# A change to a kernel

A Trainium2 kernel in raw Bass. Each change is traced through the code before it is run; then its result is given, and at the end why.

## The inputs

From the reference program:

~~~python
D_MODEL = 1024
BATCH = 1
SEQ = 512
DEPTH = 1
PLE_DIM = 256
MLA_HEADS = 4
QK_NOPE_DIM = 128
QK_ROPE_DIM = 64
QK_HEAD_DIM = QK_NOPE_DIM + QK_ROPE_DIM
V_HEAD_DIM = 128
Q_LORA_RANK = 256
KV_LORA_RANK = 128
ROPE_THETA = 10000.0
MLA_WIDTH = MLA_HEADS * V_HEAD_DIM
Q_BLOCK = 128
MLSTM_HEADS = 4
MLSTM_HEAD_DIM = 128
MLSTM_WIDTH = MLSTM_HEADS * MLSTM_HEAD_DIM
CONV_WIDTH = 4
CHUNK = 64
D_MIX = MLA_WIDTH + MLSTM_WIDTH
IN_SIZES = (Q_LORA_RANK, KV_LORA_RANK, QK_ROPE_DIM, MLSTM_WIDTH, MLSTM_WIDTH, MLSTM_WIDTH, MLSTM_WIDTH, MLSTM_HEADS, MLSTM_HEADS)
D_IN = sum(IN_SIZES)
D_FF = ((8 * D_MODEL + 3 * 256 - 1) // (3 * 256)) * 256
EPS = 1e-6
DIFF_HEADS = 4
DIFF_HEAD_DIM = 64
DIFF_WIDTH = DIFF_HEADS * 2 * DIFF_HEAD_DIM
FOX_HEADS = 8
FOX_HEAD_DIM = 64
FOX_WIDTH = FOX_HEADS * FOX_HEAD_DIM
MIX_WIDTH = DIFF_WIDTH + FOX_WIDTH
IN_COLS = 3 * DIFF_WIDTH + 3 * FOX_WIDTH + FOX_HEADS
D_FF_2 = 4 * D_MODEL
N_BUCKETS = 32
MAX_DISTANCE = 128
NEG = -1e30
def setup_inputs(seed=0):
    out = dict(first_inputs(seed))
    for name, value in second_inputs(seed + 1).items():
        if name != "x":
            out[name + "_2"] = value
    return out
def setup_inputs(seed=0):
    import zlib
    import numpy as np
    out = dict(_drawn_inputs(seed))
    spreads = {}
    factors = {'q_norm': 4.841,
     'kv_norm': 2.756,
     'conv_b': 14.835,
     'gate_bias_i': 200.0,
     'b_f_2': 48.032,
     'lam_q1_2': 200.0,
     'lam_k1_2': 4.229,
     'lam_q2_2': 120.336,
     'lam_k2_2': 21.592,
     'subln_g_2': 2.743,
     'mlstm_norm': 5.226}
    for name, (base, spread) in spreads.items():
        noise = np.random.default_rng([zlib.crc32(name.encode()), seed]).standard_normal(out[name].shape)
        drawn = base * np.exp(spread * noise) if base else spread * noise
        out[name] = __import__('jax').numpy.asarray(drawn.astype(out[name].dtype))
    for name, factor in factors.items():
        out[name] = (out[name] * factor).astype(out[name].dtype)
    return out
~~~

## The kernel

This version passes the check below. Parts that the changes do not touch are left out, as marked.

~~~python
import math
from contextlib import ExitStack
import numpy as np
import concourse.bass as bass
from concourse import mybir
F32 = mybir.dt.float32
F32R = mybir.dt.float32r
I32 = mybir.dt.int32
ALU = mybir.AluOpType
ACT = mybir.ActivationFunctionType
AXIS_X = mybir.AxisListType.X
P = 128
S = 512
ST = S // P
# ... lines 15 to 18 left out
Q_RANK, KV_RANK, ROPE, NOPE, MLA_V, MLA_H = 256, 128, 64, 128, 128, 4
ML_H, ML_D, ML_W, TAPS = 4, 128, 512, 4
# ... lines 21 to 30 left out
DF_H, DF_D, FX_H, FX_D = 4, 64, 8, 64
# ... lines 32 to 95 left out
EARLY, LATE = slice(0, S // 2), slice(S // 2, S)
PARTS = (EARLY, LATE)
def token_tiles(name):
    return range(ST // 2, ST) if name.endswith("_b") else range(ST // 2) if name in HALVED else range(ST)
Y0 = {"attn_post": 0, "attn_post_b": KD, "ffn_post": 2 * KD, "post_2": 3 * KD, "post_2_b": 4 * KD, "mlp_post_2": 5 * KD, "mlp_post_2_b": 6 * KD}
H0 = {"attn_post": 0, "attn_post_b": KD, "ffn_post": 2 * KD, "ple": 3 * KD, "post_2": 4 * KD, "post_2_b": 5 * KD, "mlp_post_2": 6 * KD}
U0 = [0, KD, 3 * KD, 4 * KD, 5 * KD]
SPLITS = ([f"mv{t}" for t in range(ST)] + ["kpe0", "kpe1", "r"] + CONV[0:2] + ["cq0", "cq1", "ckv"] + CONV[2:]
          + ["qpe0"] + [f"v{t}" for t in range(ST)] + ["kn0", "qn0", "kn1", "qn1", "qpe1", "kn2", "kn3", "qn2", "qn3"] + ["p0", "p1"]
          + ["dq0", "dk0"] + [f"bias{h}" for h in range(4)] + [f"dv{t}" for t in range(ST)]
          + ["dq1", "dk1", "dq2", "dk2", "dq3", "dk3", "fq0", "fk0", "fq1", "fk1"]
          + ["ncum"] + [f"fv{t}" for t in range(ST)] + ["fq2", "fk2", "fq3", "fk3"])
SPLIT_NO = {name: n for n, name in enumerate(SPLITS)}
ATTN = ["ml", "mla", "df", "fx"]
PASSES = {"first": ("ml", "mla"), "df": ("df",), "fx": ("fx",)}
HEADS = {"ml": ML_H, "mla": MLA_H, "df": DF_H, "fx": FX_H}
# ... lines 112 to 118 left out
        v -= HEADS[a] * ST
def halves(key, *steps):
    return {step: (key, n * KD // 2, (n + 1) * KD // 2) for n, step in enumerate(steps)}
def quarters(key, first):
# ... lines 123 to 135 stand in the diff
                   | {ML_STAT: ("mlstat", 0, KD)} | {ML_SPREAD + h: (f"mlnorm{h}", 0, KD) for h in range(ML_H)}
                   | {32: ("out1_0", 4, 6), 33: ("out1_0", 6, 8), 34: ("out1_1", 4, 6), 35: ("out1_1", 6, 8)}),
         "df": (halves("dk1", 0, 1) | halves("dq2", 2, 3) | halves("dk2", 4, 5) | halves("dq3", 6, 7) | halves("dk3", 8, 9)
                | halves("fq0", 10, 11) | halves("fk0", 12, 13) | halves("gates2", 14, 15) | halves("fq1", 16, 17) | halves("fk1", 18, 19)),
# ... lines 140 to 146 stand in the diff
    return f[0] if f and f[1] == 0 else None
def fill_ended(a, step):
    f = FILLS[a].get(step)
    return f[0] if f and f[2] == (KD // 2 if f[0][:2] == "oa" else KD) else None
# ... lines 151 to 166 left out
MIX_HI, MIX_LO, SET = 0, 8, 16
# ... lines 168 to 172 left out
POS, TURNS = 15, 7
SIN, COS = POS, TURNS
# ... lines 175 to 183 left out
def head_rows(j):
    return slice(j * HALF, (j + 1) * HALF)
# ... lines 186 to 191 left out
PROB, MO, TMP, SSUM, SQ, RSTD, NTILES = 0, 4, 8, 10, 11, 13, 14
PT_BANKS, STAT_BANK = (3, 4), 7
# ... lines 194 to 201 left out
def at_head(a, step, lag):
    first = 0
    for other in PASSES[a] if a in PASSES else PASSES["first"]:
        if other == a:
            break
        first += HEADS[other]
    h = (step - lag) // ST - first
    return h if step >= lag and (step - lag) % ST == 0 and 0 <= h < HEADS[a] else None
def ml_products(i):
    first = S // 2 if i < ST // 2 else 0
    return slice(first, first + (i + 1) * P)
def first_turn(it):
    return isinstance(it, int) and it == 0
def plan_psum(sem):
    uses, freed = {}, {}
    def use(key, bank, full, free, turns=1, step=0):
        uses[key] = (bank, freed.get(bank), full)
        freed[bank] = (free[0], free[1] + (turns - 1) * step)
    def slab(name, n=0):
        return (sem.slab_used, SLAB0[name] + n + 1)
    def split(name):
        return (sem.operand_lo, SPLIT_NO[name] + 1)
    def stat(name, used, value, bank_of=STAT_BANK):
# ... lines 225 to 227 left out
    def fill(key):
        if key[:2] == "oa":
            m = int(key[2])
            filled = (sem.slab_used, SLAB0["out2a"] + m // 2 + 1) if m % 2 else (sem.part_ready, m // 2 + 1)
            use(key, STAT_BANK, filled, (sem.part_kept, m + 1))
        elif key == "gates2":
            use(key, STAT_BANK, slab(key), (sem.forget_in, 1))
# ... lines 235 to 241 stand in the diff
            h = int(key[6])
            filled = (sem.spread_ready, NORM_NO["ml"] + 1) if h == ML_H - 1 else (sem.ml_spread, h + 1)
            use(("spread", f"ml{h}"), STAT_BANK, filled, (sem.head_normed, h + 1))
        else:
            use(key, STAT_BANK, slab(key), (sem.projected, PROJECTED.index(key) + 1))
    def attention(g):
        for step in range(units_of(g) + LAG_TAIL):
# ... lines 249 to 273 left out
    for t in range(ST):
        use(f"mv{t}", t, slab("mv", 3), split(f"mv{t}"))
    stat("attn_pre", sem.rstd_copied, 1)
    use("rg", 4, slab("rg"), (sem.rope_read, 1))
# ... lines 278 to 287 left out
    use("bias", STAT_BANK, (sem.bias_ready, 1), (sem.bias_row, 1))
# ... lines 289 to 320 left out
    use(("stat", "df"), STAT_BANK, (sem.stat_ready, n + 1), (sem.root_done, n + 1))
    for t in range(ST):
        use(f"fv{t}", (3, 4, 6, 5)[t], slab("fv", 3), split(f"fv{t}"))
    for h in range(DF_H):
        filled = (sem.spread_ready, n + 1) if h == DF_H - 1 else (sem.df_spread, h + 1)
        use(("spread", f"df{h}"), DF_SPREAD_BANKS[h], filled, (sem.head_normed, ML_H + h + 1))
    attention("fx")
    for m in range(KD // 2):
        filled = (sem.slab_used, used_by(OUT2B, m // 2)) if m % 2 else (sem.rest_ready, m // 2 + 1)
        use(("ob", m, 0), m % 2, filled, (sem.out_summed, m + 1))
    for m in range(KD // 2, KD):
        use(("ob", m, 0), (2, 3, 6, 4)[m - KD // 2], (sem.rest_ready, m - KD // 2 + 3), (sem.out_summed, m + 1))
    for m in range(KD // 2, KD):
        filled = (sem.slab_used, used_by(OUT2B, m // 2)) if m % 2 else (sem.rest_ready, m // 2 + 5)
        use(("ob", m, 1), (5, 2, 3, 6)[m - KD // 2], filled, (sem.out_summed, m + 5))
# ... lines 336 to 355 left out
class Semaphores:
    def __init__(self, new):
# ... lines 358 to 394 left out
        self.operand_lo = new("operand_lo")
# ... lines 396 to 410 left out
        self.rank_copied = new("rank_copied")
        self.rank_scaled = new("rank_scaled")
        self.pos_loaded = new("pos_loaded")
        self.angle_reduced = new("angle_reduced")
# ... lines 415 to 420 stand in the diff
        self.up_scaled = new("up_scaled")
        self.hidden_scaled = new("hidden_scaled")
        self.hidden_hi = new("hidden_hi")
        self.hidden_lo = new("hidden_lo")
# ... lines 425 to 464 left out
def build(nc, xT, pT_in, pos_in, cols_in, square_in, onehot_in, relb_in, stream, out):
    scratch = nc.dram_tensor("bias_rows", [DF_H, S], F32, kind="Internal").ap()
    with ExitStack() as ctx:
# ... lines 468 to 475 left out
        early = nc.alloc_sbuf_tensor_at("early", [P, SET, S], F32, offset=arena_at + -arena_at % 32)
        kept = early[:, MIX_HI + 4:MIX_HI + 4 + DF_H]
        tiles_at = nc.sbuf_base
        tiles = sb("tiles", [P, NTILES, S], F32)
# ... lines 480 to 499 left out
        def t(n):
            return tiles[:, n]
# ... lines 502 to 505 left out
        sem = Semaphores(lambda name: ctx.enter_context(nc.semaphore(name)))
# ... lines 507 to 513 left out
        def full(eng, key, it=0, step=0):
            b, _, (filled, value) = uses[key]
            eng.wait_ge(filled, at(value, it, step))
            return bank[b]
# ... lines 518 to 555 left out
        def _(sp):
# ... lines 557 to 574 left out
            def twice(h):
                sp.wait_ge(sem.operand_lo, SPLIT_NO[f"dk{h}"] + 1)
                for j in range(2):
                    own, other = head_rows(j), head_rows(1 - j)
                    for tile in (df_tiles(h)["k"][j], df_tiles(h)["low"][j]):
                        sp.dma_start(arena[other, tile].bitcast(F32), arena[own, tile].bitcast(F32)).then_inc(key_twice[h], 16)
            def fox_query(p):
                sp.wait_ge(sem.operand_hi, SPLIT_NO[f"fq{p}"] + 1)
                for j in range(2):
                    own = head_rows(j)
                    sp.dma_start(arena[own, FX_TILES[p]["one"][j]].bitcast(F32), arena[own, FX_TILES[p]["q"][j]].bitcast(F32)).then_inc(fox_query_set[p], 16)
            def fox_key(p):
                sp.wait_ge(sem.operand_hi, SPLIT_NO[f"fk{p}"] + 1)
                for j in range(2):
                    own, other = head_rows(j), head_rows(1 - j)
                    sp.dma_start(arena[other, FX_TILES[p]["k"][j]].bitcast(F32), arena[own, FX_TILES[p]["k"][j]].bitcast(F32)).then_inc(fox_key_set[p], 16)
            def fox_rows():
                sp.wait_ge(sem.operand_lo, SPLIT_NO["ncum"] + 1)
                for h in range(FX_H):
                    other = head_rows(1 - h % 2)
                    sp.dma_start(arena[other, FX_TILES[h // 2]["low"][h % 2]].bitcast(F32), forget_rows[other, :].bitcast(F32)).then_inc(fox_rows_set[h], 16)
# ... lines 596 to 624 left out
        def _(pool):
# ... lines 626 to 628 left out
            def sum_of_squares(name):
                for k in range(1, KD):
                    pool.wait_ge(sem.sq_done, SQ0[name] + k + 1)
                    if k > 1:
                        pool.wait_ge(sem.ssum_done, ADD0[name] + k - 1)
                    nc.gpsimd.tensor_tensor(t(SSUM), t(SSUM), t(SQ + k % 2), ALU.add).then_inc(sem.ssum_done, 1)
            sum_of_squares("attn_pre")
            pool.dma_start(early[:, POS].bitcast(I32), pos_in.partition_broadcast(P)).then_inc(sem.pos_loaded, 16)
# ... lines 637 to 642 stand in the diff
            for k in range(1, KD):
                pool.wait_ge(sem.sq_done, SQ0["pre_2"] + k + 1)
                if k > 1:
                    pool.wait_ge(sem.ssum_done, ADD0["pre_2"] + k - 1)
                nc.gpsimd.tensor_tensor(t(PROB), t(PROB), t(k), ALU.add).then_inc(sem.ssum_done, 1)
# ... lines 648 to 652 left out
            def picked(p):
                pool.wait_ge(sem.operand_hi, SPLIT_NO[f"fq{p}"] + 1)
                for j in range(2):
                    other = head_rows(1 - j)
                    last = copy(arena[other, FX_TILES[p]["one"][j]], col("pick", 2 * p + j)[other].to_broadcast([HALF, S]))
# ... lines 658 to 660 left out
            for name, part_ in (("mlp_post_2", EARLY), ("mlp_post_2_b", LATE)):
                for k in BY_POOL:
                    pool.wait_ge(sem.y_scaled, Y0[name] + k + 1)
                    nc.gpsimd.tensor_tensor(h_sb[:, k, part_], h_sb[:, k, part_], tiles[:, k, part_], ALU.add).then_inc(sem.pool_added, 1)
            pool.wait_ge(sem.bias_loaded, 16)
        @block.tensor
        def _(pe):
# ... lines 668 to 686 left out
            def pair(hi, lo, rows=slice(0, P), cols_=slice(0, S)):
# ... lines 688 to 1007 left out
            pe.wait_ge(sem.operand_lo, SPLIT_NO["p1"] + 1)
# ... lines 1009 to 1169 left out
        def _(act):
            def slab_hi(s, it=0, step=0):
# ... lines 1172 to 1177 left out
                nc.scalar.activation(w_hi[:, s % 2], raw[:, s % 2], ACT.Copy).then_inc(sem.slab_hi, 1)
            def out_hi(slabs, m):
# ... lines 1180 to 1182 left out
                nc.scalar.activation(w_hi[:, out_slot(slabs, m)], raw[:, s % 2], ACT.Copy).then_inc(sem.slab_hi, 1)
            def aside_hi(s):
                act.wait_ge(slab_loaded[s % 2], (s // 2 + 1) * 16)
                nc.scalar.activation(aside(s, 0), raw[:, s % 2], ACT.Copy).then_inc(sem.slab_hi, 1)
            def operand_hi(name, dst, src, scale=1.0):
                nc.scalar.activation(dst, src, ACT.Copy, scale=scale).then_inc(sem.operand_hi, 1)
            def stacked_hi(name, pair_, src, scale=1.0):
                for j in range(2):
                    own = head_rows(j)
                    ins = nc.scalar.activation(arena[own, pair_[j]], src[own, :], ACT.Copy, scale=scale)
                ins.then_inc(sem.operand_hi, 1)
            def root(name, width, eps="eps"):
                i = token_tiles(name)
                own = slice(i[0], i[-1] + 1)
                o = full(act, ("stat", name))
                nc.scalar.activation(roots[:, RSTD0[name], own], o[:, own], ACT.Sqrt, scale=1.0 / width, bias=col(eps)).then_inc(sem.root_done, 1)
# ... lines 1199 to 1209 left out
            def pre_hi(r, ready, s, norm=None, gain=None, also=None):
                hi = arena if r == 2 else u_hi
                for k in range(KD):
# ... lines 1213 to 1215 left out
                    nc.scalar.activation(hi[:, k], h_sb[:, k], ACT.Copy, scale=col(gain, k) if gain else 1.0).then_inc(sem.u_hi, 1)
# ... lines 1217 to 1222 left out
            def pre_hi_by_parts(r, name, norm, gain, between):
                for c, part_ in enumerate(PARTS):
                    for k in range(KD):
                        act.wait_ge(sem.h_done, H0[name] + c * KD + k + 1)
                        nc.scalar.activation(u_hi[:, k, part_], h_sb[:, k, part_], ACT.Copy, scale=col(gain, k)).then_inc(sem.u_hi, 1)
# ... lines 1228 to 1230 left out
            def rows_of_factors(name):
                nc.scalar.activation(t(RSTD), full(act, ("spread", name))[:, :], ACT.Copy).then_inc(sem.rstd_copied, 1)
# ... lines 1233 to 1237 left out
            def attention(g, softmax, head, filled=None, convert=None):
                units, unit0 = units_of(g), UNIT0[PASSES[g][0]]
                for step in range(units + LAG_TAIL):
# ... lines 1241 to 1254 left out
                    if 0 <= v < units:
# ... lines 1256 to 1260 left out
                        nc.scalar.activation(transposed(0, v % ST), by_key_tile(o, w), ACT.Copy).then_inc(sem.pT_hi, 1)
# ... lines 1262 to 1299 left out
            nc.scalar.activation(early[:, COS], early[:, TURNS], ACT.Sin, scale=-1.0, bias=col("half_pi")).then_inc(sem.rope_tables, 1)
            def rank_square(n):
                act.wait_ge(sem.rank_copied, n + 1)
                nc.scalar.activation(early[:, RANK_SQ[n]], early[:, RANK_RAW[n]], ACT.Square).then_inc(sem.sq_done, 1)
# ... lines 1304 to 1306 left out
            act.wait_ge(sem.rope_added, 1)
            for n in range(2):
                operand_hi(f"kpe{n}", arena[n * ROPE:(n + 1) * ROPE, A_KPE_H], tiles[0:ROPE, TMP])
# ... lines 1310 to 1325 left out
            for i, name in enumerate(DENSE):
# ... lines 1327 to 1337 left out
                if n == 6:
                    o = full(act, "gate_cols")
                    half = ML_H * ST
                    nc.scalar.activation(neg_m[:, :], o[:, 0:half], ACT.Copy, scale=-1.0)
                    nc.scalar.activation(exp_m[:, :], o[:, half:2 * half], ACT.Copy, scale=-1.0).then_inc(sem.gate_cols_done, 1)
                    nc.scalar.activation(bias_rows, full(act, "bias")[0:DF_H, :], ACT.Copy).then_inc(sem.bias_row, 1)
                if n >= 2:
                    act.wait_ge(sem.operand_lo, SPLIT_NO[CONV[n - 2]] + 1)
# ... lines 1346 to 1350 left out
                if n == 2:
                    for k, name in enumerate(("cq0", "cq1", "ckv")):
                        act.wait_ge(sem.rank_scaled, k + 1)
                        operand_hi(name, ar(RANK[k]), early[:, RANK_RAW[k]])
            convolved(7)
# ... lines 1356 to 1362 stand in the diff
                elif key[:2] == "qn":
                    operand_hi(key, ar(QH + int(key[2])), full(act, key)[:, :], MLA_SCALE)
                elif key == "mlstat":
                    out_gates(2, 3)
# ... lines 1367 to 1376 left out
            def plain_head(a, rows):
                def run(step):
                    h = at_head(a, step, LAG_HEAD)
                    if h is not None:
                        r, tile = rows(h)
                        nc.scalar.activation(arena[r, MIX_HI + tile], full(act, ("ctx", a, h))[r, :], ACT.Copy).then_inc(sem.mix_hi, 1)
                return run
            mla_head = plain_head("mla", lambda h: (slice(0, P), h))
            def first_head(step):
                if step in ROTARY_SPLIT:
                    n = ROTARY_SPLIT[step]
                    act.wait_ge(sem.rope_added, 2 + n)
                    stacked_hi(f"qpe{n}", A_QPE[2 * n:2 * n + 2], t(TMP), MLA_SCALE)
                h = at_head("ml", step, LAG_HEAD)
# ... lines 1391 to 1397 stand in the diff
                if 0 <= h < ML_H:
                    act.wait_ge(sem.head_normed, h + 1)
                    nc.scalar.activation(ar(MIX_HI + 4 + h), t(TMP + h % 2), ACT.Copy).then_inc(sem.ml_hi, 1)
                mla_head(step)
# ... lines 1402 to 1407 left out
            def copy_and_square(name, norm, slabs, it):
                for i in range(2):
# ... lines 1410 to 1415 left out
                    nc.scalar.activation(t(SQ + i), o[:, :], ACT.Square).then_inc(sem.sq_done, 1)
                    nc.scalar.activation(tiles[:, m], o[:, :], ACT.Copy).then_inc(sem.out_copied, 1)
            nc.scalar.activation(root_table[:, :], col("one"), ACT.Sqrt)
            def out1(m, c, part_):
# ... lines 1420 to 1422 left out
                nc.scalar.activation(tiles[:, SQ + m % 2, part_], o[:, part_], ACT.Square).then_inc(sem.sq_done, 1)
                nc.scalar.activation(tiles[:, m, part_], o[:, part_], ACT.Copy).then_inc(sem.out_copied, 1)
            for m in range(KD - 2):
# ... lines 1426 to 1431 left out
                out1(m, 0, slice(0, S))
# ... lines 1433 to 1446 left out
            def glu(it):
                for i in range(4):
# ... lines 1449 to 1453 left out
                    if i % 2 == 0:
                        act.wait_ge(sem.gate_scaled, at(m + 1, it, 2))
                        nc.scalar.activation(t(TMP + m), t(TMP + m), ACT.Silu).then_inc(sem.silu_done, 1)
                    else:
                        act.wait_ge(sem.hidden_scaled, at(m + 1, it, 2))
                        nc.scalar.activation(arena[:, at(m, it, 2)], t(SQ + m), ACT.Copy).then_inc(sem.hidden_hi, 1)
# ... lines 1460 to 1474 left out
            def keep_projection(k):
                if k == 1:
                    slab_hi(SLAB0["proj"] + 1)
                for n in range(k + 1 if k else 0, min(k + 2, KD)):
                    act.wait_ge(sem.y_scaled, Y0["ffn_post"] + n + 1)
                    nc.scalar.activation(t(n), full(act, f"proj{n}")[:, :], ACT.Copy).then_inc(sem.proj_done, 1)
            pre_hi(2, lambda k: act.wait_ge(sem.h_done, H0["ffn_post"] + k + 1), SLAB0["ple"], also=keep_projection)
            def next_hi(k):
                act.wait_ge(sem.h_done, H0["ple"] + k + 1)
                nc.scalar.activation(u_hi[:, k], h_sb[:, k], ACT.Copy, scale=col("ln_attn_pre_2", k)).then_inc(sem.u_hi, 1)
                nc.scalar.activation(t(k), h_sb[:, k], ACT.Square).then_inc(sem.sq_done, 1)
            for m in range(KD):
# ... lines 1487 to 1491 left out
                nc.scalar.activation(t(TMP + m % 2), o[:, :], ACT.Sigmoid).then_inc(sem.ple_sigmoid, 1)
# ... lines 1493 to 1527 left out
            for h in range(DF_H):
# ... lines 1529 to 1531 left out
                nc.scalar.activation(t(SQ + h % 2), kept[:, h], ACT.Square).then_inc(sem.sq_done, 1)
# ... lines 1533 to 1541 left out
            for h in range(DF_H):
                act.wait_ge(sem.head_normed, ML_H + h + 1)
                nc.scalar.activation(ar(MIX_HI + h), t(TMP + h % 2), ACT.Copy).then_inc(sem.mix_hi, 1)
            slab_hi(SLAB0["fv"] + 3)
            tokens_hi("fv", VH, "pre_2")
            def fx_filled(key):
# ... lines 1548 to 1551 left out
                nc.scalar.activation(part[:, m], full(act, key)[:, :], ACT.Copy).then_inc(sem.part_kept, 1)
            attention("fx", {"fx": softmax_exp("fx")}, plain_head("fx", fx_rows), fx_filled)
            nc.scalar.activation(root_table[:, :], col("one"), ACT.Sqrt)
            def ob(m, c, part_):
# ... lines 1556 to 1558 left out
                nc.scalar.activation(tiles[:, SQ + m % 2, part_], tiles[:, m, part_], ACT.Square).then_inc(sem.sq_done, 1)
            def late_ob(m):
                act.wait_ge(sem.out_summed, m + 1 + KD // 2)
                act.wait_ge(sem.ssum_done, ADD0["post_2_b"] + max(m - 5, 0))
                nc.scalar.activation(tiles[:, SQ + m % 2, LATE], tiles[:, m, LATE], ACT.Square).then_inc(sem.sq_done, 1)
# ... lines 1564 to 1594 left out
            for half in range(2):
                first = KF1 + half * HALF2
                def up(it, half=half, first=first):
                    for i in range(2):
# ... lines 1599 to 1603 left out
                        nc.scalar.activation(arena[:, at(i, it, 2)], t(SQ + i), ACT.Copy).then_inc(sem.hidden_hi, 1)
# ... lines 1605 to 1609 left out
                def down(it, tiles_=range(2), half=half):
                    for i in tiles_:
# ... lines 1612 to 1614 left out
                        if half == 0:
                            o = full(act, ("down", 0, i), it, 4)
                            nc.scalar.activation(tiles[:, m], o[:, :], ACT.Copy).then_inc(sem.half_copied, 1)
                        else:
# ... lines 1619 to 1621 left out
                            nc.scalar.activation(t(SQ + i), tiles[:, m], ACT.Square).then_inc(sem.sq_done, 1)
# ... lines 1623 to 1634 left out
        def _(dve):
# ... lines 1636 to 1640 left out
            def tt(o, a, b, op):
                return nc.vector.tensor_tensor(o, a, b, op)
# ... lines 1643 to 1661 left out
            def operand_lo(name, dst, src, hi, scale=1.0):
                dve.wait_ge(sem.operand_hi, SPLIT_NO[name] + 1)
                low(dst, src, hi, scale).then_inc(sem.operand_lo, 1)
            def stacked_lo(name, hi, lo, src, scale, swap):
                dve.wait_ge(sem.operand_hi, SPLIT_NO[name] + 1)
                for j in range(2):
                    own = head_rows(j)
# ... lines 1669 to 1693 left out
            def inverse_root(name):
                n = RSTD0[name]
                dve.wait_ge(sem.root_done, NORM_NO[name] + 1)
                if name not in ("ml", "df"):
                    i = token_tiles(name)
                    own = slice(i[0], i[-1] + 1)
# ... lines 1700 to 1744 left out
            def post_norm_by_parts(name, gain, r, pre_gain, between):
                for c, part_ in enumerate(PARTS):
                    own = name + "_b" * c
# ... lines 1748 to 1752 left out
                    def scaled(k):
                        if k >= 2:
                            dve.wait_ge(sem.h_done, H0[own] + k - 1)
                        stt(tiles[:, TMP + k % 2, part_], tiles[:, k, part_], col(gain, k), factor[:, part_], ALU.mult, ALU.mult).then_inc(sem.y_scaled, 1)
                    def added(k):
                        dve.wait_ge(sem.y_scaled, Y0[own] + k + 1)
                        tt(h_sb[:, k, part_], h_sb[:, k, part_], tiles[:, TMP + k % 2, part_], ALU.add).then_inc(sem.h_done, 1)
# ... lines 1760 to 1832 left out
            def lambda_products():
                dve.wait_ge(sem.cols_loaded, 16)
                c = COLS["lam"]
                tt(lam_prod[0:DF_D, :], cols[0:DF_D, c:c + 2], cols[0:DF_D, c + 2:c + 4], ALU.mult).then_inc(sem.lambda_product, 1)
# ... lines 1837 to 1881 left out
            nc.vector.tensor_scalar(f, f, cols[rows, c + 1:c + 2], None, ALU.add).then_inc(sem.gate_rows, 1)
            nc.vector.tensor_scalar(r, r, cols[rows, c:c + 1], None, ALU.add).then_inc(sem.gate_rows, 1)
# ... lines 1884 to 1889 left out
            def rank_taken(n):
                tt(early[:, RANK_RAW[n]], full(dve, ("cq0", "cq1", "ckv")[n])[:, :], t(RSTD), ALU.mult).then_inc(sem.rank_copied, 1)
# ... lines 1892 to 1896 left out
            tt(tiles[second, TMP + 1], o[first, :], early[first, SIN], ALU.mult).then_inc(sem.rope_read, 1)
            dve.wait_ge(sem.rope_read, 1)
            link(tt(tiles[low_rows, TMP], tiles[low_rows, TMP], tiles[low_rows, TMP + 1], ALU.subtract))
            tt(tiles[low_rows, TMP], tiles[low_rows, TMP], tiles[low_rows, RSTD], ALU.mult).then_inc(sem.rope_added, 1)
# ... lines 1901 to 1907 left out
            tt(r, r, a, ALU.subtract).then_inc(sem.r_done, 1)
            dve.wait_ge(sem.r_done, 1)
            rank_taken(2)
            dve.wait_ge(sem.operand_lo, SPLIT_NO["kpe1"] + 1)
            link(nc.vector.tensor_tensor_scan(m, r, r, 0.0, ALU.max, ALU.max))
            tt(bm, m, a, ALU.add).then_inc(sem.gate_scanned, 1)
            operand_lo("r", arena[GATE_F_ROW:GATE_F_ROW + ML_H, ROWS], r, arena[rows, ROWS])
            slab_lo(SLAB0[DENSE[0]])
            def convolved(n):
                h, keys = n // 2, n % 2
                dve.wait_ge(sem.conv_silu, n + 1)
                operand_lo(CONV[n], ar((KL if keys else QL) + h), conv_tile(n), ar((KH if keys else QH) + h), ML_SCALE if keys else 1.0)
            def ranks_scaled():
                factor = rstd("cq")
                for n in range(2):
                    stt(early[:, RANK_RAW[n]], early[:, RANK_RAW[n]], col("q_norm", n), factor[:, :], ALU.mult, ALU.mult).then_inc(sem.rank_scaled, 1)
                factor = rstd("ckv")
                stt(early[:, RANK_RAW[2]], early[:, RANK_RAW[2]], col("kv_norm"), factor[:, :], ALU.mult, ALU.mult).then_inc(sem.rank_scaled, 1)
            def out_gate(h):
                tt(t(MO + h), full(dve, f"mo{h}")[:, :], t(RSTD), ALU.mult).then_inc(sem.gate_in, 1)
# ... lines 1928 to 1931 left out
            for i, name in enumerate(DENSE):
# ... lines 1933 to 1945 left out
                tt(o, z[:, :], t(RSTD), ALU.mult).then_inc(sem.conv_in, 1)
# ... lines 1947 to 1951 left out
                for d in range(1, TAPS):
                    ins = stt(acc[:, d:S], o[:, 0:S - d], col("conv_w", (TAPS - 1 - d) * 8 + h), acc[:, d:S], ALU.mult, ALU.add)
# ... lines 1954 to 1960 left out
                if n == 1:
                    ranks_scaled()
                elif n == 2:
                    for k, name in enumerate(("cq0", "cq1", "ckv")):
# ... lines 1965 to 1977 stand in the diff
                elif key == "mlstat":
                    every = rstds[:, RSTD0["ml"]:RSTD0["ml"] + ML_H].rearrange("p h n -> p (h n)")
                    stt(every, full(dve, ("stat", "ml"))[:, 0:ML_H * ST], 1.0 / ML_D, guard, ALU.mult, ALU.add).then_inc(sem.ml_mean, 1)
# ... lines 1981 to 1983 left out
            def first_split(key):
                if key[0] == "v":
                    operand_lo(key, u_lo[:, int(key[1])], bank[uses[key][0]][:, :], u_hi[:, int(key[1])])
                elif key[:2] == "kn":
                    operand_lo(key, u_lo[:, 4 + int(key[2])], bank[uses[key][0]][:, :], u_hi[:, 4 + int(key[2])])
# ... lines 1989 to 2004 left out
            def ml_normed(h):
# ... lines 2006 to 2008 left out
                link(stt(t(TMP + h % 2), early[:, ML_KEPT[h]], col("mlstm_norm", h), factor[:, :], ALU.mult, ALU.mult))
                dve.wait_ge(sem.out_gate, h + 1)
                tt(t(TMP + h % 2), t(TMP + h % 2), t(MO + h), ALU.mult).then_inc(sem.head_normed, 1)
# ... lines 2012 to 2018 left out
            mla_head = plain_head("mla", lambda h: (slice(0, P), h))
# ... lines 2020 to 2027 left out
                link(stt(by_head, sums, -1.0, least, ALU.mult, ALU.max))
                link(stt(by_head, by_head, SMALLEST, sums, ALU.max, ALU.max))
                link(stt(guard, guard, EPS, guard, ALU.mult, ALU.mult))
# ... lines 2031 to 2036 stand in the diff
                    stacked_lo(f"qpe{n}", both, both, t(TMP), MLA_SCALE, swap=True)
                h = step - ML_SPREAD - 2
                if 0 <= h < ML_H:
                    dve.wait_ge(sem.ml_hi, h + 1)
                    low(ar(MIX_LO + 4 + h), t(TMP + h % 2), ar(MIX_HI + 4 + h)).then_inc(sem.ml_lo, 1)
# ... lines 2042 to 2056 left out
            for m in range(KD - 2):
# ... lines 2058 to 2063 left out
                add_part("attn_post", m, m, slice(0, S))
# ... lines 2065 to 2078 left out
            def hidden(m, tile, lo, first, it):
                dve.wait_ge(sem.hidden_hi, at(first + tile + 1, it, 2))
                low(arena[:, at(lo + tile, it, 2)], t(SQ + m), arena[:, at(tile, it, 2)]).then_inc(sem.hidden_lo, 1)
            def glu(it):
                for i in range(4):
# ... lines 2084 to 2092 left out
                    if i % 2 == 0:
                        if not first_turn(it):
                            dve.wait_ge(sem.hidden_lo, at(m - 1, it, 2))
                        tt(t(TMP + m), o[:, :], t(RSTD), ALU.mult).then_inc(sem.gate_scaled, 1)
                    else:
                        tt(t(SQ + m), o[:, :], t(RSTD), ALU.mult).then_inc(sem.up_scaled, 1)
                        dve.wait_ge(sem.up_scaled, at(m + 1, it, 2))
                        dve.wait_ge(sem.silu_done, at(m + 1, it, 2))
                        tt(t(SQ + m), t(SQ + m), t(TMP + m), ALU.mult).then_inc(sem.hidden_scaled, 1)
# ... lines 2102 to 2125 left out
            def ple(m):
# ... lines 2127 to 2130 left out
                tt(gate, gate, t(m), ALU.mult).then_inc(sem.ple_scaled, 1)
                dve.wait_ge(sem.ple_scaled, m + 1)
                tt(h_sb[:, m], h_sb[:, m], gate, ALU.add).then_inc(sem.h_done, 1)
# ... lines 2134 to 2143 left out
            def projected(key):
                n = PROJECTED.index(key)
                o = full(dve, key)
                if n:
                    dve.wait_ge(sem.operand_lo, SPLIT_NO[PROJECTED[n - 1]] + 1)
                tt(t(TMP), o[:, :], t(RSTD), ALU.mult).then_inc(sem.projected, 1)
# ... lines 2150 to 2167 left out
            def differential(v, e, w):
                p0, p1 = (tiles[:, PROB + exp_slot("df", v, j), 0:w] for j in range(2))
# ... lines 2170 to 2181 left out
            def df_taken(key):
# ... lines 2183 to 2185 left out
                tt(raw_f, full(dve, key)[rows, :], tiles[rows, RSTD], ALU.mult).then_inc(sem.forget_in, 1)
# ... lines 2187 to 2194 left out
            nc.vector.tensor_scalar(f, raw_f, cols[rows, c:c + 1], None, ALU.add).then_inc(sem.forget_row, 1)
# ... lines 2196 to 2201 left out
            nc.vector.tensor_tensor_scan(f, zero, a, 0.0, ALU.add, ALU.subtract).then_inc(sem.forget_cum, 1)
            slab_lo(SLAB0["fv"] + 1)
            inverse_root("df")
            dve.wait_ge(sem.operand_hi, SPLIT_NO["ncum"] + 1)
            low(forget_rows[GATE_F_ROW:GATE_F_ROW + FX_H, :], f, forget_rows[rows, :])
            low(forget_rows[HALF + GATE_F_ROW:HALF + GATE_F_ROW + FX_H, :], f, forget_rows[rows, :]).then_inc(sem.operand_lo, 1)
            slab_lo(SLAB0["fv"] + 2)
            def df_normed(h):
                factor = full(dve, ("spread", f"df{h}"))
                stt(t(TMP + h % 2), kept[:, h], sub_gain[:, 0:1], factor[:, :], ALU.mult, ALU.mult).then_inc(sem.head_normed, 1)
# ... lines 2212 to 2228 left out
            def ob(m, c, part_):
# ... lines 2230 to 2232 left out
                tt(tiles[:, m, part_], o[:, part_], part[:, m, part_], ALU.add).then_inc(sem.out_summed, 1)
# ... lines 2234 to 2276 left out
            for half in range(2):
                first = KF1 + half * HALF2
                def up(it, half=half, first=first):
                    for i in range(2):
# ... lines 2281 to 2292 left out
                        stt(t(TMP + i), o[:, :], 0.0, t(RSTD), ALU.max, ALU.mult).then_inc(sem.relu_done, 1)
# ... lines 2294 to 2296 left out
                        tt(t(SQ + i), t(TMP + i), t(TMP + i), ALU.mult).then_inc(sem.hidden_scaled, 1)
# ... lines 2298 to 2303 left out
                def down(it, tiles_=range(2), half=half):
                    for i in tiles_:
                        for n in range(2):
                            slab_lo(SLAB0[f"down_{half}"] + 2 * i + n, it, 4)
                        if half == 1:
                            o = full(dve, ("down", 1, i), it, 4)
                            m = at(i, it, 2)
                            tt(tiles[:, m], tiles[:, m], o[:, :], ALU.add).then_inc(sem.half_added, 1)
# ... lines 2312 to 2318 left out
            def last_sum(c, part_):
                o = full(dve, ("last", c))
                tt(tiles[:, KD - 1, part_], tiles[:, KD - 1, part_], o[:, part_], ALU.add).then_inc(sem.half_added, 1)
# ... lines 2322 to 2324 left out
            for c, (name, part_) in enumerate((("mlp_post_2", EARLY), ("mlp_post_2_b", LATE))):
                factor = rstd(name)
                for k in range(KD):
# ... lines 2328 to 2330 left out
                    if k not in BY_POOL:
                        dve.wait_ge(sem.y_scaled, Y0[name] + k + 1)
                        tt(h_sb[:, k, part_], h_sb[:, k, part_], tiles[:, k, part_], ALU.add).then_inc(sem.h_done, 1)
                    if c == 0 and k == KD - 3:
                        inverse_root("mlp_post_2_b")
def blocks(w, rows, columns):
    return np.concatenate([w[r * P:(r + 1) * P, c] for r in rows for c in columns], axis=1)
def by_feature(w, columns):
    return [blocks(w, range(k, min(k + SLAB, len(w) // P)), [columns]) for k in range(0, len(w) // P, SLAB)]
def by_token(w, c):
    return [blocks(w, [2 * n, 2 * n + 1], [slice(c, c + S)]) for n in range(KD // 2)]
def by_group(w):
    return by_token(w, 0)
def each_tile(w, c, width):
    return [slab for n in range(c, c + width, P) for slab in by_feature(w, slice(n, n + P))]
def pack(i):
    w = i["w_in"]
    zeros = np.zeros((D, P), np.float32)
    gates1, gates2 = zeros.copy(), zeros.copy()
# ... lines 2350 to 2362 stand in the diff
    keys = [ukv[:, h * head_kv:h * head_kv + NOPE] for h in range(MLA_H)]
    slabs += [np.concatenate(x, axis=1) for x in (rotary(0) + values, keys + [queries(0), queries(1)], rotary(1) + [queries(2), queries(3)])]
    gate_up = [w[:, n:n + P] for n in range(0, FF1, P) for w in (i["w_gate"], i["w_up"])]
    o, first = each_tile(i["w_out"], 0, D), by_group(np.concatenate(gate_up[:GROUP], axis=1))
    slabs += o[0:2] + [first[0], o[2], first[1], o[3], first[2], o[4], first[3]] + o[5:8]
    for w in gate_up[GROUP:]:
        slabs += by_feature(w, slice(0, P))
    slabs += each_tile(i["w_down"], 0, D)
    for c in (0, D // 2):
        slabs.append(np.concatenate([blocks(i["w_ple_proj"], range(2), [slice(n, n + P)]) for n in range(c, c + D // 2, P)], axis=1))
# ... lines 2373 to 2380 left out
    slabs += fox[0] + by_feature(gates2, slice(0, P)) + fox[1] + by_token(w, 5 * W2) + fox[2] + fox[3]
    o = [np.concatenate([blocks(i["w_out_2"], range(4 * half, 4 * half + 4), [slice(n * P, (n + 1) * P)]) for n in (m, m + 1)], axis=1)
# ... lines 2383 to 2389 left out
    stream = np.zeros((NSLABS, P, SLAB * P), np.float32)
# ... lines 2391 to 2394 left out
def columns(i):
    c = np.zeros((P, NCOLS), np.float32)
    def put(name, v):
        v = np.ascontiguousarray(v).reshape(-1, P).T
# ... lines 2399 to 2411 left out
    n = np.arange(P) % (ROPE // 2)
    c[:, COLS["inv_freq"]] = np.float32(10000.0) ** (-(2 * n).astype(np.float32) / np.float32(ROPE))
# ... lines 2414 to 2450 left out
~~~

## The check

Each version is built for the chip and then run in the instruction-level simulator with its race detector on. The run must end, and the outputs must be finite and agree with the reference within bounds. A version can fail by a data race, a semaphore race, a deadlock, NaN or inf, wrong values, a read of memory that it has not written, or a refusal by the build. The simulator fills memory that was never written with NaN and refuses most reads of bytes that still belong to an earlier tile. The race detector takes semaphore waits and drains, with what follows from them, as order. Queue order serves between TensorE's matmuls and transposes, except in the row-tile case below; on another engine it does not order a compute instruction's write after an earlier compute instruction's read, whatever the distance. It also counts as data races, when nothing orders them, two engines on one PSUM bank and 32-partition quadrant, reads included; two matmuls from different row tiles of one tiling mode into one bank and quadrant; and two Pool instructions in which different Q7 cores both read or both write the same 16 partitions, the cores being counted from each operand's start partition. A wait on an engine's compute instruction covers its earlier compute instructions. Most reads of SBUF or PSUM bytes last written under another tensor's name are refused, padding included.

## Change 1, to the kernel above

~~~diff
--- before.py
+++ after.py
@@ -123,13 +123,13 @@
     return {first + n: (key, 2 * n, 2 * n + 2) for n in range(4)}
 def eighth(m, step):
     return {step + n: (f"oa{m}", 2 * n, 2 * n + 2) for n in range(2)}
-EXPANSIONS = {0: "qpe0", 1: "qpe1", 3: "v0", 5: "v1", 7: "v2", 8: "v3", 10: "kn0", 11: "qn0", 13: "kn1", 14: "qn1",
-              16: "qpe2", 17: "qpe3", 19: "kn2", 20: "kn3", 21: "qn2", 23: "qn3"}
+EXPANSIONS = {0: "qpe0", 2: "v0", 4: "v1", 6: "v2", 8: "v3", 10: "kn0", 11: "qn0", 13: "kn1", 14: "qn1",
+              16: "qpe1", 18: "kn2", 20: "kn3", 21: "qn2", 23: "qn3"}
 EXPANDED = list(EXPANSIONS.values())
-EXPANSION_SLAB = {key: ("exp0", "exp1", "exp2")[(key in ("kn0", "kn1", "kn2", "kn3", "qn0", "qn1")) + 2 * (key in ("qpe2", "qpe3", "qn2", "qn3"))]
+EXPANSION_SLAB = {key: ("exp0", "exp1", "exp2")[(key in ("kn0", "kn1", "kn2", "kn3", "qn0", "qn1")) + 2 * (key in ("qpe1", "qn2", "qn3"))]
                   for key in EXPANDED}
-EXPANSION_BLOCK = {"qpe0": 0, "qpe1": 2, "v0": 4, "v1": 4, "v2": 4, "v3": 4, "kn0": 0, "kn1": 1, "kn2": 2, "kn3": 3, "qn0": 4, "qn1": 6,
-                   "qpe2": 0, "qpe3": 2, "qn2": 4, "qn3": 6}
+EXPANSION_BLOCK = {"qpe0": 0, "v0": 4, "v1": 4, "v2": 4, "v3": 4, "kn0": 0, "kn1": 1, "kn2": 2, "kn3": 3, "qn0": 4, "qn1": 6,
+                   "qpe1": 0, "qn2": 4, "qn3": 6}
 LAST_EXPANSION = ("v3", "kn3", "qn3")
 ML_STAT, ML_SPREAD = 24, 26
 FILLS = {"first": ({step: (key, 0, KD) for step, key in EXPANSIONS.items()}
@@ -140,7 +140,8 @@
          "fx": (quarters("fq2", 0) | quarters("fk2", 4) | quarters("fq3", 8) | quarters("fk3", 12)
                 | eighth(0, 16) | eighth(1, 18) | eighth(2, 20) | eighth(3, 23) | eighth(4, 25) | eighth(5, 28) | eighth(6, 31) | eighth(7, 34))}
 FIRST_CONVERT = {3: "exp0", 9: "exp1", 22: "exp2"}
-ROTARY_SPLIT = {3: 0, 19: 1}
+ROTARY_JOIN = {5: 0, 20: 1}
+ROTARY_SPLIT = {6: 0, 21: 1}
 SECOND_OUT = 24
 def fill_begun(a, step):
     f = FILLS[a].get(step)
@@ -235,7 +236,7 @@
         elif key in EXPANDED:
             n = EXPANDED.index(key)
             filled = slab(EXPANSION_SLAB[key]) if key in LAST_EXPANSION else (sem.expanded, sum(k not in LAST_EXPANSION for k in EXPANDED[:n + 1]))
-            use(key, STAT_BANK, filled, (sem.rope_read, 2 + int(key[3])) if key[:3] == "qpe" else split(key))
+            use(key, STAT_BANK, filled, (sem.rope_copied, int(key[3]) + 1) if key[:3] == "qpe" else split(key))
         elif key == "mlstat":
             use(("stat", "ml"), STAT_BANK, (sem.stat_ready, NORM_NO["ml"] + 1), (sem.ml_mean, 1))
         elif key[:6] == "mlnorm":
@@ -415,6 +416,9 @@
         self.angle_abs = new("angle_abs")
         self.rope_tables = new("rope_tables")
         self.rope_read = new("rope_read")
+        self.rope_copied = new("rope_copied")
+        self.rope_swapped = new("rope_swapped")
+        self.rope_turned = new("rope_turned")
         self.rope_added = new("rope_added")
         self.silu_done = new("silu_done")
         self.gate_scaled = new("gate_scaled")
@@ -637,6 +641,13 @@
             pool.wait_ge(sem.bias_near, 1)
             pool.dma_start(scratch, bias_rows).then_inc(sem.bias_stored, 16)
             pool.wait_ge(sem.bias_stored, 16)
+            def swap_halves(n):
+                pool.wait_ge(sem.rope_copied, n + 1)
+                for q in range(P // (ROPE // 2)):
+                    own, other = (slice(x * ROPE // 2, (x + 1) * ROPE // 2) for x in (q, q ^ 1))
+                    pool.dma_start(tiles[own, SQ + 1], tiles[other, SQ]).then_inc(sem.rope_swapped, 16)
+            for n in range(MLA_H // 2):
+                swap_halves(n)
             pool.wait_ge(sem.hidden_scaled, KF1)
             for k in range(2):
                 pool.dma_start(t(TMP + k), pT_in[k * P:(k + 1) * P, :]).then_inc(sem.p_loaded, 16)
@@ -1356,7 +1367,9 @@
             act.wait_ge(sem.gate_cols_done, 1)
             nc.scalar.activation(exp_m[:, :], exp_m[:, :], ACT.Exp).then_inc(sem.least_done, 1)
             def first_filled(key):
-                if key[0] == "v":
+                if key[:3] == "qpe":
+                    nc.scalar.activation(t(SQ), full(act, key)[:, :], ACT.Copy).then_inc(sem.rope_copied, 1)
+                elif key[0] == "v":
                     operand_hi(key, u_hi[:, int(key[1])], full(act, key)[:, :])
                 elif key[:2] == "kn":
                     operand_hi(key, u_hi[:, 4 + int(key[2])], full(act, key)[:, :])
@@ -1391,7 +1404,7 @@
                 if h is not None:
                     o = full(act, ("ctx", "ml", h))
                     if h == ML_H - 1:
-                        act.wait_ge(sem.rope_read, 2 + 3)
+                        act.wait_ge(sem.rope_read, 3)
                     nc.scalar.activation(early[:, ML_KEPT[h]], o[:, :], ACT.Copy)
                     nc.scalar.activation(early[:, ML_SQ[h]], o[:, :], ACT.Square).then_inc(sem.sq_done, 1)
                 h = step - ML_SPREAD - 2
@@ -1965,13 +1978,15 @@
                         operand_lo(name, ar(RANK_LOW[k]), early[:, RANK_RAW[k]], ar(RANK[k]))
             dve.wait_ge(sem.gate_cols_done, 1)
             def qpe_taken(key):
-                n, swapped = divmod(int(key[3]), 2)
-                if not swapped:
-                    dve.wait_ge(sem.operand_lo, SPLIT_NO["qpe0" if n else "kpe1"] + 1)
-                tt(t(TMP + swapped), full(dve, key)[:, :], early[:, SIN if swapped else COS], ALU.mult).then_inc(sem.rope_read, 1)
-                if swapped:
-                    dve.wait_ge(sem.rope_read, 3 + 2 * n)
-                    tt(t(TMP), t(TMP), t(TMP + 1), ALU.add).then_inc(sem.rope_added, 1)
+                n = int(key[3])
+                dve.wait_ge(sem.operand_lo, SPLIT_NO["qpe0" if n else "kpe1"] + 1)
+                dve.wait_ge(sem.rope_copied, n + 1)
+                tt(t(TMP), t(SQ), early[:, COS], ALU.mult).then_inc(sem.rope_read, 1)
+            def rotary_join(n):
+                dve.wait_ge(sem.rope_swapped, 16 * (n + 1) * P // (ROPE // 2))
+                tt(t(SQ + 1), t(SQ + 1), early[:, SIN], ALU.mult).then_inc(sem.rope_turned, 1)
+                dve.wait_ge(sem.rope_turned, n + 1)
+                tt(t(TMP), t(TMP), t(SQ + 1), ALU.add).then_inc(sem.rope_added, 1)
             def first_taken(key):
                 if key[:3] == "qpe":
                     qpe_taken(key)
@@ -2031,6 +2046,8 @@
             def first_head(step):
                 if step == ML_STAT - 3:
                     ml_guard()
+                if step in ROTARY_JOIN:
+                    rotary_join(ROTARY_JOIN[step])
                 if step in ROTARY_SPLIT:
                     n = ROTARY_SPLIT[step]
                     both = A_QPE[2 * n:2 * n + 2]
@@ -2350,13 +2367,13 @@
     gates1[:, 0:ROPE] = w[:, C_ROPE:C_ROPE + ROPE]
     gates1[:, ROPE:ROPE + ML_H] = w[:, C_MI:C_MI + ML_H]
     gates1[:, ROPE + GATE_F_ROW:ROPE + GATE_F_ROW + ML_H] = w[:, C_MF:C_MF + ML_H]
-    swap = np.r_[ROPE // 2:ROPE, 0:ROPE // 2]
     slabs = by_token(w, C_MV) + by_feature(gates1, slice(0, P)) + each_tile(w, 0, Q_RANK + KV_RANK)
     for h in range(ML_H):
         slabs += [slab for c in (C_MQ, C_MK, C_MO) for slab in each_tile(w, c + h * P, P)]
     uq, ukv, head, head_kv = i["w_uq"], i["w_ukv"], NOPE + ROPE, NOPE + MLA_V
     def rotary(n):
-        return [blocks(uq, range(2), [np.concatenate([h * head + NOPE + order for h in (2 * n, 2 * n + 1)])]) for order in (np.arange(ROPE), swap)]
+        own = blocks(uq, range(2), [np.concatenate([h * head + NOPE + np.arange(ROPE) for h in (2 * n, 2 * n + 1)])])
+        return [own, np.zeros_like(own)]
     def queries(h):
         return blocks(uq, range(2), [slice(h * head, h * head + NOPE)])
     values = [ukv[:, h * head_kv + NOPE:(h + 1) * head_kv] for h in range(MLA_H)]
~~~

### Trace

1. The hunks, in order.
- Expansion tables: `qpe0..3` become `qpe0`, `qpe1`. Values move to steps 2, 4, 6, 8; `qpe1` to 16; `kn2` to 18. `EXPANSION_SLAB` and `EXPANSION_BLOCK` follow. All go through `STAT_BANK`.
- `ROTARY_JOIN` is added at steps 5 and 20; `ROTARY_SPLIT` moves from 3, 19 to 6, 21.
- `plan_psum`: a qpe bank is freed by `rope_copied` instead of `rope_read`.
- Three new semaphores: `rope_copied`, `rope_swapped`, `rope_turned`.
- Pool: `swap_halves` issues four DMAs per pair, from slot `SQ` (11) to slot `SQ + 1` (12).
- ACT: `first_filled` copies a qpe bank to `t(SQ)`; the wait before the last ml head goes from `rope_read` 5 to 3.
- DVE: `qpe_taken` multiplies `t(SQ)` by COS; `rotary_join` multiplies by SIN and adds. `first_head` calls it.
- `pack`: the swapped weight block becomes zeros.

2. Slab blocks. `rotary(n)` still returns two entries, `own` and zeros of the same shape, so block 4 for values and queries keeps its place. `qpe0` and `qpe1` both take block 0, of exp0 and exp2. The index tables close.

3. Swap arithmetic. `range(P // (ROPE // 2))` is `range(4)`, with q to q^1 giving 0-1, 1-0, 2-3, 3-2 in rows of 32. Two heads of 64 rows make that the rotary half swap. Each DMA adds 16, so a pair adds 64, and `16 * (n + 1) * P // (ROPE // 2)` is 64 and 128. Source and destination each take 32 partitions through dim 0 in SBUF, which is legal, and the Pool queue carries an ordinary copy.

4. Could pair 1's DMAs fill pair 0's count of 64? The Trainium skill's DMA page warns that DMAs in flight on one semaphore can meet a wait between them. Pair 1 starts after `rope_copied` 2, whose ACT copy waits for the `qpe1` fill. The previous user of the bank is `qn1` (step 14), freed by `split("qn1")`, a DVE increment. Where DVE reaches it, the join at step 5 with its wait for 64 lies before it. The same chain orders the rewrite of `t(SQ)` after the DMA reads and the DVE read. This closes.

5. `rope_added` counts: the key part makes 1, join 0 makes 2, join 1 makes 3. ACT waits `2 + n`, so 2 and 3. Correct. In `rope_read`, the key part makes 1 and the two `qpe_taken` make 2 and 3, so the value 3 is reachable.

6. Do the moved steps keep the order that the split counters assume? `SPLITS` is not in the diff. It reads `+ ["qpe0"] + [f"v{t}" for t in range(ST)] + ["kn0", "qn0", "kn1", "qn1", "qpe1", "kn2", ...`. The indices: mv 0-3, kpe0, kpe1, r 4-6, two CONV 7-8, the ranks 9-11, six CONV 12-17, so `qpe0` is 18, `v0` 19, `v1` 20, `qn1` 26, `qpe1` 27, `kn2` 28. `operand_hi` and `operand_lo` both stand at 18 when the attention steps begin. The counters carry no names, so the `v0` values need the qpe0 increment as well.

7. Before the change the qpe0 split ran at step 3 and `v0` was filled at step 3. Now `v0` is filled at step 2 and `v1` at step 4, while qpe0 joins at 5 and splits at 6. The lines that set the lag between a fill and its consumer are left out (the body of `attention`). The old schedule bounds one of them: `qpe1` filled at step 1 had to be taken on DVE before DVE's own `stacked_lo` at step 3, because that waited for `operand_hi`, which ACT raised only after `rope_added` 2. So the taking lag is at most 2. A similar short lag follows from the spreads, filled on successive steps from 26 through one bank: each needs the previous head's `head_normed`, and ACT expects that at `ML_SPREAD + 2 + h`.

8. The first trips with such lags. ACT converts `v0` by about step 4: `operand_hi` goes to 19. DVE, in `operand_lo("v0", ...)`, executes `dve.wait_ge(sem.operand_hi, SPLIT_NO[name] + 1)`, a wait for 20. The missing increment can come from two places only.

9. First source: qpe0's `stacked_hi` at ACT step 6. It stands behind `act.wait_ge(sem.rope_added, 2 + n)`, value 2. That increment is made by `rotary_join(0)` at DVE step 5, behind the blocked `v0` split on DVE's in-order queue. So it does not come.

10. Second source: ACT's conversion of `v1`, which needs the `v1` fill. PE fills `v1` into `STAT_BANK` after the bank's last freed value, `split("v0")`, that is `operand_lo` at least 20. `operand_lo` is 18, and the two increments that 20 is meant to count are `v0`'s own and qpe0's. PE waits on DVE, DVE on ACT, and ACT on PE or on DVE's join. The cycle is closed.

11. Would a longer split lag on DVE escape it? If `v0` were split after step 6, `operand_lo` 20 would still need DVE past step 6 while PE stands at the `v1` fill of step 4. ACT and DVE would have to run steps 5 and 6 of the attention on PE output from step 4 or before. The printed lines do not show such slack. The bound of 2 in step 7 is for the taking call, so the split lag itself is inferred, though back-to-back fills such as `kn0` at 10 and `qn0` at 11 point the same way.

12. The second pair repeats it. `kn2` is filled at 18 and its split waits for `operand_hi` 29, which counts qpe1 (27). qpe1 is split at step 21, after a join at 20 behind the `kn2` split, and `kn3` at step 20 needs `split("kn2")`. The same shape.

13. Remaining place: `act.wait_ge(sem.rope_read, 3)` now covers only the COS read of pair 1. The SIN read of `rotary_join(1)` at step 20 raises `rope_turned`, on which ACT does not wait there. Whether `ML_KEPT[3]` or `ML_SQ[3]` lies over tile 15, and the value of `LAG_HEAD`, are left out. If the head copy comes before step 21 over that tile, it would race, but only after the point of step 10.

14. Bank release by `rope_copied` is sound: ACT is now the only reader of the qpe bank, and the increment sits on its copy. `t(SQ)` and `t(SQ + 1)` are wholly written before DVE reads them, by the ACT copy and the four DMAs.

15. Weighing. The swap itself is sound. The moved steps put `v0` and `v1` ahead of qpe0 in the streams while `SPLITS` still counts qpe0 first. The wait for `operand_hi` 20 in `v0`'s split then sits in front of the join that it depends on, so a hang around steps 2 to 6 is the forecast. The possible SIN race comes later and rests on unseen values.

Verdict before the run: it deadlocks (chance of passing: 6 in 100).

### Result

The version deadlocked.

~~~text
DeadlockException: Deadlock detected!
simulate(): machine quiescent with 16 timeline(s) still parked — deadlock:
  Core 0: DVE waits for ACT, ACT waits for DVE.
  The program has branches, so an instruction said to be still to come may never run.
  Core 0: DVE is stuck at I-8382 (TensorTensor, kernel.py:1655): operand_hi (Sem136) is 19 and must be >= 20. ACT I-6447 (Activation, kernel.py:1199) would add 1, but comes 1 instruction after I-6445, where ACT is stuck; 43 more instructions would add to it.
  Core 0: ACT is stuck at I-6445 (Activation, ke
~~~

## Trying a fix

Steps 8 to 10 hold: DVE at I-8382 has `operand_hi` 19 and needs 20 for `v0`; ACT's I-6447, likely `v1`, sits behind stuck I-6445. `SPLITS` must follow the moved steps; pair 1 (step 12) joins earlier, and step 13's SIN read needs `rope_turned` 2.

~~~diff
--- before.py
+++ after.py
@@ -102,5 +102,5 @@
 U0 = [0, KD, 3 * KD, 4 * KD, 5 * KD]
 SPLITS = ([f"mv{t}" for t in range(ST)] + ["kpe0", "kpe1", "r"] + CONV[0:2] + ["cq0", "cq1", "ckv"] + CONV[2:]
-          + ["qpe0"] + [f"v{t}" for t in range(ST)] + ["kn0", "qn0", "kn1", "qn1", "qpe1", "kn2", "kn3", "qn2", "qn3"] + ["p0", "p1"]
+          + ["v0", "v1", "qpe0", "v2", "v3"] + ["kn0", "qn0", "kn1", "qn1", "kn2", "qpe1", "kn3", "qn2", "qn3"] + ["p0", "p1"]
           + ["dq0", "dk0"] + [f"bias{h}" for h in range(4)] + [f"dv{t}" for t in range(ST)]
           + ["dq1", "dk1", "dq2", "dk2", "dq3", "dk3", "fq0", "fk0", "fq1", "fk1"]
@@ -141,6 +141,6 @@
                 | eighth(0, 16) | eighth(1, 18) | eighth(2, 20) | eighth(3, 23) | eighth(4, 25) | eighth(5, 28) | eighth(6, 31) | eighth(7, 34))}
 FIRST_CONVERT = {3: "exp0", 9: "exp1", 22: "exp2"}
-ROTARY_JOIN = {5: 0, 20: 1}
-ROTARY_SPLIT = {6: 0, 21: 1}
+ROTARY_JOIN = {5: 0, 18: 1}
+ROTARY_SPLIT = {6: 0, 20: 1}
 SECOND_OUT = 24
 def fill_begun(a, step):
@@ -1405,5 +1405,5 @@
                     o = full(act, ("ctx", "ml", h))
                     if h == ML_H - 1:
-                        act.wait_ge(sem.rope_read, 3)
+                        act.wait_ge(sem.rope_turned, 2)
                     nc.scalar.activation(early[:, ML_KEPT[h]], o[:, :], ACT.Copy)
                     nc.scalar.activation(early[:, ML_SQ[h]], o[:, :], ACT.Square).then_inc(sem.sq_done, 1)
~~~

`v0` and `v1` now wait for `operand_hi` 19 and 20, `qpe0` for 21, `v2` for 22. Splits at 6 and 20 lie two steps after the fills of `v1` and `kn2`, so a lag of up to two steps likely keeps this order. The join at 18 follows the fill at 16. `rope_turned` 2 also covers the COS read. Risks are the unseen lag, a consumer that relied on the old numbers, and a hidden fault in the tiles of the swap. Chance of passing: 71 in 100.

The patched version passed the check.

The run confirms that the patched version has no deadlock or race in the check; it was not run on a chip. The new order in `SPLITS` cures the fault. "Step 13's SIN read needs `rope_turned` 2" is not shown: it rests on left-out tiles and `LAG_HEAD`. That wait and pair 1's earlier steps were not run alone. They give up two steps of room for the swap DMAs before their join, and one before the split.

## Why change 1 failed

The rule comes from the code: the counters are nameless and every wait is `SPLIT_NO[name] + 1`, so a count must follow the issue order. The passing kernel split qpe0 at step 3, where `v0` was only being filled, so its listed order held. On a chip the same waits would hang; the Trainium skill's hang page names unsatisfiable semaphore waits as a cause.

The trace in hindsight. Steps 6 to 8 decided it. In step 10, "ACT on PE or on DVE's join" is likely not how this run stopped: the message gives ACT waiting on DVE, and by the printed line numbers the next adder falls on `operand_hi`'s activation, so ACT stands before what is likely v1's conversion, on DVE work not printed. The PE edge through `split("v0")` is real in the code, but the message does not name it. Steps 7, 8 and 11 rested on left-out lags. Step 12's second cycle (29 wanted, 28 present) was not run, and the patched version lists `kn2` ahead of qpe1, which removes it too. Step 13's possible SIN overwrite stays open: the patched version waits for `rope_turned` 2 there and joins pair 1 at step 18, so its passing run does not tell whether the wait for `rope_read` 3 would have raced.

To carry over. When a change moves splits between steps of an interleaved schedule, recount the list behind the shared semaphore: each wait of index plus one must be met by increments the producing engine can issue without work that the waiting engine does only after that wait.
